# A change to a kernel

A Trainium2 kernel in raw Bass for eight cores. Each change is traced through the code before it is run; then its result is given, and at the end why.

## The inputs

From the reference program:

~~~python
D_MODEL = 1024
BATCH = 4
SEQ = 4096
DEPTH = 1
N_HEADS_A = 8
HEAD_DIM_A = 64
V_DIM_A = 2 * HEAD_DIM_A
QK_WIDTH_A = N_HEADS_A * 2 * HEAD_DIM_A
WIDTH_A = N_HEADS_A * V_DIM_A
Q_BLOCK = 128
CHUNK = 128
N_GROUPS_B = 8
GROUP_DIM_B = 128
WIDTH_B = N_GROUPS_B * GROUP_DIM_B
SECTION_SIZES = (QK_WIDTH_A, QK_WIDTH_A, WIDTH_A, WIDTH_A, WIDTH_B, WIDTH_B, WIDTH_B, D_MODEL, D_MODEL)
IN_WIDTH = 3 * QK_WIDTH_A + WIDTH_A + 3 * WIDTH_B + 2 * D_MODEL
EPS = 1e-6
SUBLN_EPS = 1e-5
NEG_INF = -1e30
def setup_inputs(seed: int = 0) -> dict:
    key = jax.random.key(seed)
    ks = jax.random.split(key, 20)
    f32 = jnp.float32
    nrm = lambda k, shp, s: jax.random.normal(k, shp, f32) * s
    return {
        "x": jax.random.normal(ks[0], (BATCH, SEQ, D_MODEL), f32),
        "norm_g": 1.0 + nrm(ks[1], (DEPTH, D_MODEL), 0.02),
        "w_in": nrm(ks[2], (DEPTH, D_MODEL, IN_WIDTH), D_MODEL ** -0.5),
        "lam_q1": nrm(ks[3], (DEPTH, HEAD_DIM_A), 0.1),
        "lam_k1": nrm(ks[4], (DEPTH, HEAD_DIM_A), 0.1),
        "lam_q2": nrm(ks[5], (DEPTH, HEAD_DIM_A), 0.1),
        "lam_k2": nrm(ks[6], (DEPTH, HEAD_DIM_A), 0.1),
        "subln_g": 1.0 + nrm(ks[7], (DEPTH, V_DIM_A), 0.02),
        "ln_b_g": 1.0 + nrm(ks[8], (DEPTH, WIDTH_B), 0.02),
        "ln_b_b": nrm(ks[9], (DEPTH, WIDTH_B), 0.02),
        "w_s": nrm(ks[10], (DEPTH, N_GROUPS_B, CHUNK, CHUNK), CHUNK ** -0.5),
        "b_s": 1.0 + nrm(ks[11], (DEPTH, N_GROUPS_B, CHUNK), 0.02),
        "w_a": nrm(ks[12], (DEPTH, WIDTH_A, D_MODEL), WIDTH_A ** -0.5),
        "w_b": nrm(ks[13], (DEPTH, WIDTH_B, D_MODEL), WIDTH_B ** -0.5),
        "w_out": nrm(ks[14], (DEPTH, D_MODEL, D_MODEL), D_MODEL ** -0.5),
        "final_g": 1.0 + nrm(ks[15], (D_MODEL,), 0.02),
    }
~~~

## The kernel

This version passes the check below. Parts that the changes do not touch are left out, as marked.

~~~python
import contextlib
import numpy as np
import ml_dtypes
import concourse.bass as bass
import concourse.mybir as mybir
from concourse.bass_utils import run_bass_kernel_spmd
F32 = mybir.dt.float32
BF16 = mybir.dt.bfloat16
I32 = mybir.dt.int32
AF = mybir.ActivationFunctionType
ALU = mybir.AluOpType
NPBF = ml_dtypes.bfloat16
D = 1024
SEQ = 4096
NB = 32
NOWN = 16
NH = 8
EPS = 1e-6
SUBLN_EPS = 1e-5
LAM_INIT = 0.8 - 0.6 * 1.0
NEG = -30000.0
VW = 130
NX = 10
NP = 4
NWB = 4
WINDOW = [2, 3, 5, 9, 16, 16, 16, 16]
C_Q, C_K, C_V, C_ZA, C_U, C_VB, C_ZB, C_GA, C_GB = [i * 1024 for i in range(9)]
NPROJ = 20
HEADS = [7, 6, 5, 4, 3, 2, 1, 0]
GRAIN = [128, 128, 256, 512, 512, 512, 512, 512]
NDJ = 16
SPAN = {128: 127, 256: 383, 512: 895}
NQUANTA = 8 * NPROJ
def head_steps(h):
    W = WINDOW[h]
# ... lines 36 to 46 left out
def bias_column(h, kind, dj):
    return (h * 3 + kind) * NDJ + dj
NBIAS = 3 * NDJ * NH
def segments(h, step):
    G, j, which, c0, c1, i_d = step
# ... lines 52 to 85 left out
def tiles():
    return [(half, tg, c4) for half in range(2) for tg in range(4) for c4 in range(4)]
def first_units():
    return [0, 1, 2, 8, 9, 10, 3, 11] + [12, 13, 14, 15] + [u for i in range(4, 8) for u in (i, 12 + i)]
def first_schedule():
    units, done, out = first_units(), 0, []
    for t in range(NB):
        groups = max(0, (t - 2) // 4)
        ready = 0
        while ready < NPROJ and (units[ready] % 4 + 4 * (4 <= units[ready] < 8 or units[ready] >= 16)) < groups:
            ready += 1
        if t >= 8:
            done = min(done + 8, 8 * ready)
        out.append(done)
    return out
# ... lines 101 to 121 left out
def build_nc():
    nc = bass.Bass("TRN2", target_bir_lowering=False)
    def din(name, shape, dt=F32):
        return nc.dram_tensor(name, list(shape), dt, kind="ExternalInput").ap()
    x_d = din("x", [SEQ, D])
    w_in_d = din("w_in", [D, 9 * D])
# ... lines 128 to 142 left out
    out_d = nc.dram_tensor("out", [NOWN * 128, D], F32, kind="ExternalOutput").ap()
# ... lines 144 to 147 left out
    def sbuf(stack, name, shape, dt):
        return stack.enter_context(nc.sbuf_tensor("sb_" + name, list(shape), dt))
    def semaphore(name):
        return es.enter_context(nc.semaphore(name))
    with es:
        psall = es.enter_context(nc.psum_tensor("psall", [128, 4096], F32))
        def bank(i):
            return psall[:, i * 512:(i + 1) * 512]
        def tbank(i):
            return bank(i).bitcast(BF16)[:, 0:1024].rearrange("p (c t) -> p c t", c=8)
# ... lines 158 to 172 left out
        fst = sbuf(es, "fst", [128, 5 * NOWN], F32)
        epsc = sbuf(es, "epsc", [128, 1], F32)
        ones = sbuf(es, "ones", [128, 128], BF16)
        with es1:
            hT_oth = sbuf(es1, "hT_oth", [128, 8, NOWN * 128], BF16)
            V, KT, QT, wQ, wK, wV = [], [], [], [], [], []
            for b_ in range(2):
                V.append(sbuf(es1, "V%d" % b_, [128, NB, VW], BF16))
                KT.append(sbuf(es1, "KT%d" % b_, [128, SEQ], BF16))
                QT.append(sbuf(es1, "QT%d" % b_, [128, NOWN * 128], BF16))
                wQ.append(sbuf(es1, "wQ%d" % b_, [128, 8, 256], BF16))
                wK.append(sbuf(es1, "wK%d" % b_, [128, 8, 256], BF16))
                wV.append(sbuf(es1, "wV%d" % b_, [128, 8, 256], BF16))
                if b_ == 0:
                    with es1a:
                        xt = [sbuf(es1a, "xt%d" % i, [128, D], F32) for i in range(NX)]
                        xs = [sbuf(es1a, "xs%d" % i, [128, D], BF16) for i in range(2)]
                        st0 = sbuf(es1a, "st0", [128, 4 * NB], F32)
                        gbc = sbuf(es1a, "gbc", [128, D], F32)
            P = [sbuf(es1, "P%d" % i, [128, 2, 512], BF16) for i in range(NP)]
# ... lines 193 to 196 left out
            tri01 = sbuf(es1, "tri01", [128, 128], F32)
            trim = sbuf(es1, "trim", [128, 128], BF16)
            bias = sbuf(es1, "bias", [128, NBIAS], F32)
            lamv = sbuf(es1, "lamv", [128, 4 * 64], F32)
            junkp = sbuf(es1, "junkp", [128, 64], F32)
        with es2:
            WB = [sbuf(es2, "wh%d" % i, [128, 8, 512], BF16) for i in range(NWB)]
            Z = sbuf(es2, "Z", [128, NOWN, D], BF16)
            YA = sbuf(es2, "YA", [128, 8, NOWN * 128], BF16)
            YB = sbuf(es2, "YB", [128, 8, NOWN * 128], BF16)
            tA = [sbuf(es2, "tA%d" % i, [128, 512], BF16) for i in range(2)]
            tB = [sbuf(es2, "tB%d" % i, [128, 512], BF16) for i in range(2)]
        MT = Z[:].rearrange("p s d -> p (s d)").rearrange("p (c t) -> p c t", c=8)
        xr = [o_n[:].rearrange("p s d -> p (s d)").bitcast(F32)[:, i * D:(i + 1) * D] for i in range(8)]
        xr += [YA[:].rearrange("p c t -> p (c t)").bitcast(F32)[:, i * D:(i + 1) * D] for i in range(8)]
        fgb = c3[:].rearrange("p g t -> p (g t)")
        s_const = semaphore("s_const")
        s_mask_c = semaphore("s_mask_c")
        s_bias = semaphore("s_bias")
        s_lamv = semaphore("s_lamv")
        s_sgc = semaphore("s_sgc")
        s_gbc = semaphore("s_gbc")
        s_x = [semaphore("s_x%d" % i) for i in range(NX)]
        s_wqkv = [[semaphore("s_w%s%d" % (c, i)) for c in "kqv"] for i in range(2)]
        s_wh = [semaphore("s_wh%d" % i) for i in range(NWB)]
        s_c2 = semaphore("s_c2")
        s_fg = semaphore("s_fg")
        s_xr = [semaphore("s_xr%d" % i) for i in range(NOWN)]
        s_out = semaphore("s_out")
        s_sq = semaphore("s_sq")
        s_ms = semaphore("s_ms")
        s_rt = semaphore("s_rt")
        s_rc = semaphore("s_rc")
        s_xs = semaphore("s_xs")
        s_tp = semaphore("s_tp")
        s_hta = semaphore("s_hta")
        s_htd = semaphore("s_htd")
        s_lamp = semaphore("s_lamp")
        s_lame = semaphore("s_lame")
        s_ssz = semaphore("s_ssz")
        s_vones = semaphore("s_vones")
        s_proj = semaphore("s_proj")
        s_pev = semaphore("s_pev")
        s_pea = semaphore("s_pea")
        s_qk = semaphore("s_qk")
        s_exp = semaphore("s_exp")
        s_pv = semaphore("s_pv")
        s_mask = semaphore("s_mask")
        s_oc = [semaphore("s_oc%d" % i) for i in range(3)]
        s_ch = semaphore("s_ch")
        s_rs = semaphore("s_rs")
        s_full = [semaphore("s_full%d" % i) for i in range(8)]
        s_empty = [semaphore("s_empty%d" % i) for i in range(8)]
        s_wsb = semaphore("s_wsb")
        s_vbs = semaphore("s_vbs")
        s_on = semaphore("s_on")
        s_vn = semaphore("s_vn")
        s_unit = semaphore("s_unit")
        s_fsq = semaphore("s_fsq")
        s_fms = semaphore("s_fms")
        s_frt = semaphore("s_frt")
        s_fo2 = semaphore("s_fo2")
        STEPS = [(p, st) for p in range(NH) for st in head_steps(HEADS[p])]
        DONE = [d for p in range(NH) for d in quanta_of(p)]
        FIRST = [sum(1 for p, _ in STEPS if p < q) for q in range(NH + 1)]
        NSTEPS = len(STEPS)
        MASKED = [sum(1 for _, s in STEPS[:n] if s[5] >= 0 and not s[2]) for n in range(NSTEPS + 1)]
        PVS = [sum(1 for _, s in STEPS[:n] if s[5] < 0 or s[2] or s[4] - s[3] > 128) for n in range(NSTEPS + 1)]
        def group_of(n):
            return 4 * STEPS[n][0] + STEPS[n][1][0]
        LAST_IN = {}
        for n, (p, (G, j, which, c0, c1, i_d)) in enumerate(STEPS):
            for i in range(c0 // 128, c1 // 128):
                for m in range(2):
                    ob = (2 * i + m) // 3
                    LAST_IN[4 * p + G, ob] = n
        USE = psum_uses()
        WSRC = [(w_in_d, C_VB), (w_in_d, C_VB + 512), (w_in_d, C_ZA), (w_in_d, C_ZA + 512),
                (w_in_d, C_U), (w_in_d, C_U + 512), (w_in_d, C_ZB), (w_in_d, C_ZB + 512),
                (w_a_d, 0), (w_in_d, C_GA), (w_a_d, 512), (w_in_d, C_GA + 512),
                (w_b_d, 0), (w_in_d, C_GB), (w_b_d, 512), (w_in_d, C_GB + 512),
                (w_out_d, 0), (w_out_d, 512)]
        LAST_OF = [("vb", hf, NOWN - 1) for hf in range(2)]
        LAST_OF += [(job, half, 3, 3) for job in ("za", "u", "zb") for half in range(2)]
        LAST_OF += [("g", br, half, 3, 3) for br in range(2) for half in range(2)]
        JOB_OF = [0, 1, 2, 3, 4, 5, 6, 7, 8, 8, 9, 9, 10, 10, 11, 11, 12, 12]
        def hT_blk(bi):
            return (hT_own, bi) if bi < NOWN else (hT_oth, bi - NOWN)
        def oreg(i, m):
            r = 2 * i + m
            return psall[:, (4 + r // 3) * 512 + (r % 3) * VW:(4 + r // 3) * 512 + (r % 3 + 1) * VW], r // 3
        FIRST_UNITS = first_units()
        def evicted(p, u):
            return NPROJ // 2 + NPROJ * (p - 1) + u + 1
        def full(eng, key):
            b, used = USE[key]
            eng.wait_ge(s_full[b], used + 1)
        def emptied(eng, key):
            b, used = USE[key]
            eng.wait_ge(s_empty[b], used + 1)
        def gate_read(eng, a):
            if a < 32:
                eng.wait_ge(s_unit, a + 1)
            else:
                br, n = divmod(a - 32, 32)
                emptied(eng, ("y", br) + tiles()[n])
        def ht_done(eng, t):
            if t % 2 == 0:
                eng.wait_ge(s_hta, t // 2 + 1)
            else:
                eng.wait_ge(s_htd, t // 2 + 1)
        def sp_program():
            e = nc.sync
            for t in range(NB):
                if t == 1:
                    e.dma_start(out=gbc[:], in_=ng_d[:].partition_broadcast(128)).then_inc(s_gbc, 16)
                    e.dma_start(out=ident[:], in_=ident_d[:, :]).then_inc(s_const, 16)
                if t == NX:
                    e.dma_start(out=sgc[:], in_=sgc_d[:, :]).then_inc(s_sgc, 16)
                    e.dma_start(out=lamv[:], in_=lam_d[:].partition_broadcast(128)).then_inc(s_lamv, 16)
                    e.dma_start(out=trim[:], in_=tri_d[:, :]).then_inc(s_mask_c, 16)
                    e.dma_start(out=bias[:], in_=bias_d[:, :]).then_inc(s_bias, 16)
                if t >= NX:
                    e.wait_ge(s_xs, t - NX + 1)
                e.dma_start(out=xt[t % NX][:], in_=x_d[t * 128:(t + 1) * 128, :]).then_inc(s_x[t % NX], 16)
            e.dma_start(out=wst[:], in_=wst_d.rearrange("g s t -> s g t")).then_inc(s_c2, 16)
            e.dma_start(out=tri01[:], in_=tri01_d[:, :]).then_inc(s_c2, 16)
# ... lines 324 to 326 left out
            full(e, ("ya", NOWN - 1))
            for s in range(8):
                e.dma_start(out=xr[s], in_=x_d[s * 128:(s + 1) * 128, :]).then_inc(s_xr[s], 16)
            e.wait_ge(s_unit, 32)
            e.dma_start(out=fgb, in_=fg_d[:].partition_broadcast(128)).then_inc(s_fg, 16)
            full(e, ("y", 0, 1, 3, 3))
            for s in range(8, NOWN):
                e.dma_start(out=xr[s], in_=x_d[s * 128:(s + 1) * 128, :]).then_inc(s_xr[s], 16)
            for s in range(NOWN):
                for hf in range(2):
                    e.wait_ge(s_fo2, 2 * s + hf + 1)
                    e.dma_start(out=out_d[s * 128:(s + 1) * 128, hf * 512:(hf + 1) * 512],
                                in_=xr[s][:, hf * 512:(hf + 1) * 512]).then_inc(s_out, 16)
            e.wait_ge(s_out, 16 * 2 * NOWN)
        def pool_program():
            e = nc.gpsimd
            def v_ones(b_):
                e.memset(V[b_][:, :, 128:129], 1.0).then_inc(s_vones, 1)
                e.memset(V[b_][:, :, 129:130], 0.0).then_inc(s_vones, 1)
            def pair_weights(pp):
                hp = HEADS[2 * pp] // 2
                for wt, c0, s_w in ((wK, C_K, 0), (wQ, C_Q, 1), (wV, C_V, 2)):
                    e.dma_start(out=wt[pp % 2][:], in_=w_in_d[:, c0 + hp * 256:c0 + (hp + 1) * 256].rearrange(
                        "(dc p) c -> p dc c", p=128)).then_inc(s_wqkv[pp % 2][s_w], 16)
            def gate_weights(n, ch):
                src, c0 = WSRC[n]
                e.dma_start(out=WB[n % NWB][:, :, ch * 256:(ch + 1) * 256],
                            in_=src[:, c0 + ch * 256:c0 + (ch + 1) * 256].rearrange(
                                "(dc p) c -> p dc c", p=128)).then_inc(s_wh[n % NWB], 16)
            v_ones(0)
            e.wait_ge(s_x[0], 16)
            pair_weights(0)
            e.wait_ge(s_hta, NOWN)
            e.wait_ge(s_htd, NOWN)
            v_ones(1)
            pair_weights(1)
            e.wait_ge(s_mask_c, 16)
            step_weights = 0
            for n, (p, (G, j, which, c0, c1, i_d)) in enumerate(STEPS):
                if n == FIRST[p] and p in (2, 4):
                    e.wait_ge(s_proj, NPROJ * p)
                    pair_weights(p // 2 + 1)
                if p == NH - 1 and step_weights < 8:
                    if step_weights == 0:
                        e.wait_ge(s_proj, NPROJ * NH)
                    gate_weights(step_weights // 2, step_weights % 2)
                    step_weights += 1
                if i_d >= 0 and not which:
                    e.wait_ge(s_exp, n + 1)
                    blk = P[n % NP][:, :, c0:c0 + 128]
                    e.tensor_tensor(out=blk, in0=blk, in1=trim[:, :].unsqueeze(1).to_broadcast([128, 2, 128]),
                                    op=ALU.mult).then_inc(s_mask, 1)
            for n in range(NWB, len(WSRC)):
                full(e, LAST_OF[JOB_OF[n - NWB]])
                for ch in range(2):
                    gate_weights(n, ch)
        def pe_program():
            e = nc.tensor
            def transposes(t):
                e.wait_ge(s_xs, t + 1)
                if t >= 4:
                    ht_done(e, t - 4)
                for dc in range(8):
                    mm = e.transpose(tbank(t % 4)[:, dc, :], xs[t % 2][:, dc * 128:(dc + 1) * 128], ident[:])
                mm.then_inc(s_tp, 1)
            def quantum(p, k):
                u, q = divmod(k, 8)
                b = 7
                if p == 0:
                    i = u
                    u = FIRST_UNITS[i]
                    b = 4 + i % 4
                    if q == 0 and i >= 4:
                        e.wait_ge(s_pea if i % 2 else s_pev, (i - 4) // 2 + 1)
                    if q == 0:
                        for t in range(4 * (u % 4), 4 * (u % 4) + 4):
                            ht_done(e, t + NOWN * (4 <= u < 8 or u >= 16))
                elif q == 0:
                    e.wait_ge(s_pev, evicted(p, u) - 1)
                w0 = HEADS[p] % 2 * 128
                wi = p // 2 % 2
                if q == 0 and p % 2 == 0 and u in (0, 8, 12):
                    e.wait_ge(s_wqkv[wi][{0: 0, 8: 1, 12: 2}[u]], 16 * (p // 4 + 1))
                if u < 12:
                    wt = wK[wi] if u < 8 else wQ[wi]
                    tg = u if u < 8 else u - 8
                    ht = hT_own if tg < 4 else hT_oth
                    lo = (tg % 4) * 512
                    mm = e.matmul(bank(b), lhsT=wt[:, q, w0:w0 + 128], rhs=ht[:, q, lo:lo + 512],
                                  start=(q == 0), stop=(q == 7))
                else:
                    b4 = q // 2
                    ht, lb = hT_blk((u - 12) * 4 + b4)
                    for dc in range(4 * (q % 2), 4 * (q % 2) + 4):
                        mm = e.matmul(bank(b)[:, b4 * 128:(b4 + 1) * 128], lhsT=ht[:, dc, lb * 128:(lb + 1) * 128],
                                      rhs=wV[wi][:, dc, w0:w0 + 128], start=(dc == 0), stop=(dc == 7))
                if q == 7:
                    mm.then_inc(s_proj, 1)
            def qk(n):
                p, (G, j, which, c0, c1, i_d) = STEPS[n]
                bi = NOWN * which + j
                if n == 0:
                    e.wait_ge(s_pev, NPROJ // 2)
                    e.wait_ge(s_pea, NPROJ // 2)
                elif n == FIRST[p]:
                    e.wait_ge(s_pev, evicted(p, 11))
                if n >= 2:
                    e.wait_ge(s_exp, n - 1)
                for m in range(2):
                    S = bank(2 * (n % 2) + m)
                    mm = e.matmul(S[:, c0:c1], lhsT=KT[p % 2][64 * m:64 * m + 64, bi * 128:(bi + 1) * 128],
                                  rhs=QT[p % 2][64 * m:64 * m + 64, G * 512 + c0:G * 512 + c1], start=True, stop=True)
                mm.then_inc(s_qk, 1)
            begun = set()
            def pv_block(n, i):
                p, (G, j, which, c0, c1, i_d) = STEPS[n]
                g = 4 * p + G
                for m in range(2):
                    reg, ob = oreg(i, m)
                    first = (g, ob) not in begun
                    begun.add((g, ob))
                    if g and first:
                        e.wait_ge(s_oc[ob], g)
                    mm = e.matmul(reg, lhsT=P[n % NP][:, m, i * 128:(i + 1) * 128], rhs=V[p % 2][:, NOWN * which + j, :],
                                  start=first, stop=False, skip_group_check=True)
                return mm
            def pv(n):
                p, (G, j, which, c0, c1, i_d) = STEPS[n]
                if n == 0:
                    e.wait_ge(s_vones, 2)
                elif n == FIRST[p]:
                    e.wait_ge(s_vones, 4)
                    e.wait_ge(s_pev, evicted(p, 19))
                if which and i_d >= 0:
                    e.wait_ge(s_mask, MASKED[n])
                    mm = pv_block(n - 1, i_d)
                if PVS[n + 1] > PVS[n]:
                    e.wait_ge(s_exp, n + 1)
                for i in range(c0 // 128, c1 // 128):
                    if which or i != i_d:
                        mm = pv_block(n, i)
                if PVS[n + 1] > PVS[n]:
                    mm.then_inc(s_pv, 1)
            e.wait_ge(s_const, 16)
            sched = first_schedule()
            for t in range(NB):
                transposes(t)
                for k in range(sched[t - 1] if t else 0, sched[t]):
                    quantum(0, k)
            for k in range(sched[-1], NQUANTA):
                quantum(0, k)
            qk(0)
            for n in range(NSTEPS):
                p = STEPS[n][0]
                if n + 1 < NSTEPS:
                    qk(n + 1)
                quanta = range(DONE[n - 1] if n > FIRST[p] else 0, DONE[n])
                late = len(quanta) and quanta[0] % 8 == 0
                if late:
                    pv(n)
# ... lines 487 to 490 left out
            def ready(key):
                b, used = USE[key]
                if used:
                    e.wait_ge(s_empty[b], used)
                elif 4 <= b < 7:
                    e.wait_ge(s_oc[b - 4], 4 * NH)
                return b
            def channel_major(key, wt, srcT, c4, tg):
                b = ready(key)
                for dc in range(8):
                    mm = e.matmul(bank(b), lhsT=wt[:, dc, c4 * 128:(c4 + 1) * 128],
                                  rhs=srcT[:, dc, tg * 512:(tg + 1) * 512], start=(dc == 0), stop=(dc == 7))
                mm.then_inc(s_full[b], 1)
            e.wait_ge(s_exp, NSTEPS)
            e.wait_ge(s_pev, evicted(NH - 1, NPROJ - 1))
            e.wait_ge(s_wsb, 1)
            for hf in range(2):
                b = ready(("rw", hf))
                e.matmul(bank(b), lhsT=ones[:], rhs=wsb[:, 4 * hf:4 * hf + 4, :], start=True, stop=True
                         ).then_inc(s_full[b], 1)
            for hf in range(2):
                e.wait_ge(s_wh[hf], 32)
                for s in range(NOWN):
                    b = ready(("vb", hf, s))
                    for dc in range(8):
                        mm = e.matmul(bank(b), lhsT=hT_own[:, dc, s * 128:(s + 1) * 128], rhs=WB[hf][:, dc, :],
                                      start=(dc == 0), stop=(dc == 7))
                    mm.then_inc(s_full[b], 1)
            for half, tg, c4 in tiles():
                if tg == 0 and c4 == 0:
                    e.wait_ge(s_wh[2 + half], 32)
                channel_major(("za", half, tg, c4), WB[2 + half], hT_own, c4, tg)
            for n, (half, tg, c4) in enumerate(tiles()):
                if tg == 0 and c4 == 0:
                    e.wait_ge(s_wh[half], 64)
                channel_major(("u", half, tg, c4), WB[half], hT_own, c4, tg)
# ... lines 527 to 533 left out
            for half, tg, c4 in tiles():
                if tg == 0 and c4 == 0:
                    e.wait_ge(s_wh[2 + half], 64)
                channel_major(("zb", half, tg, c4), WB[2 + half], hT_own, c4, tg)
# ... lines 538 to 540 left out
                for i in range(4):
                    mm = e.matmul(bank(b)[:, i * 128:(i + 1) * 128], lhsT=Z[:, 4 * tg + i, g * 128:(g + 1) * 128],
                                  rhs=wsb[:, g, :], start=True, stop=True)
                mm.then_inc(s_full[b], 1)
            for br in range(2):
                srcT = YB if br else YA
                for half, tg, c4 in tiles():
                    wy = 2 * half
                    if tg == 0 and c4 == 0:
                        e.wait_ge(s_wh[wy], 32 * (3 + br))
                        e.wait_ge(s_wh[wy + 1], 32 * (3 + br))
                    if half == 0 and c4 == 0:
                        if br:
                            e.wait_ge(s_unit, 16 + 4 * tg + 4)
                        else:
                            for s in range(4 * tg, 4 * tg + 4):
                                emptied(e, ("ya", s))
                    channel_major(("y", br, half, tg, c4), WB[wy], srcT, c4, tg)
                    channel_major(("g", br, half, tg, c4), WB[wy + 1], hT_own, c4, tg)
            e.wait_ge(s_wh[0], 160)
            e.wait_ge(s_wh[1], 160)
            for s in range(NOWN):
                e.wait_ge(s_unit, 32 + 16 + 4 * (s // 4) + 4)
                for hf in range(2):
                    b = ready(("out", hf, s))
                    for ec in range(8):
                        mm = e.matmul(bank(b), lhsT=MT[:, ec, s * 128:(s + 1) * 128], rhs=WB[hf][:, ec, :],
                                      start=(ec == 0), stop=(ec == 7))
                    mm.then_inc(s_full[b], 1)
        def act_program():
            e = nc.scalar
            def square(t):
                c4 = 4 * t
                e.wait_ge(s_x[t % NX], 16 * (t // NX + 1))
                if t:
                    e.wait_ge(s_sq, t)
                e.activation(out=junk[:], in_=xt[t % NX][:], func=AF.Square,
                             accum_out=st0[:, c4:c4 + 1]).then_inc(s_sq, 1)
            def root(t):
                c4 = 4 * t
                e.wait_ge(s_ms, t + 1)
                e.activation(out=st0[:, c4 + 2:c4 + 3], in_=st0[:, c4 + 1:c4 + 2], func=AF.Sqrt).then_inc(s_rt, 1)
            def evict(t):
                e.wait_ge(s_tp, t + 1)
                ht, lb = hT_blk(t)
                e.activation(out=ht[:, :, lb * 128:(lb + 1) * 128], in_=tbank(t % 4),
                             func=AF.Copy).then_inc(s_hta, 1)
            def proj_evict(i):
                u = FIRST_UNITS[i]
                e.wait_ge(s_proj, i + 1)
                if u < 12:
                    dst = KT if u < 8 else QT
                    lo = u * 512 if u < 8 else (u - 8) * 512
                    ins = e.activation(out=dst[0][:, lo:lo + 512], in_=bank(4 + i % 4), func=AF.Copy)
                else:
                    vg = u - 12
                    ins = e.activation(out=V[0][:, vg * 4:(vg + 1) * 4, 0:128],
                                       in_=bank(4 + i % 4).rearrange("p (b e) -> p b e", b=4), func=AF.Copy)
                ins.then_inc(s_pea, 1)
            sched = first_schedule()
            done = 0
            for i in range(NB + 4):
                if i < NB:
                    square(i)
                if 0 <= i - 1 < NB:
                    root(i - 1)
                if 0 <= i - 3 < NB and (i - 3) % 2 == 0:
                    evict(i - 3)
                units = sched[i - 4] // 8 if i >= 4 else 0
                for k in range(done, units):
                    if k % 2:
# ... lines 612 to 617 left out
            e.wait_ge(s_lamp, 2)
            e.activation(out=lamw[:, 2:4], in_=lamw[:, 0:2], func=AF.Exp).then_inc(s_lame, 1)
            e.wait_ge(s_bias, 16)
            for n, (p, step) in enumerate(STEPS):
# ... lines 622 to 624 left out
                S = psall[:, (n % 2) * 1024:(n % 2 + 1) * 1024].rearrange("p (m n) -> p m n", m=2)
                for a, b, col in segments(HEADS[p], step):
                    ex = e.activation(out=P[n % NP][:, :, a:b], in_=S[:, :, a:b], func=AF.Exp, scale=0.125,
                                      bias=bias[:, col:col + 1])
                ex.then_inc(s_exp, 1)
            for hf in range(2):
                for s in range(NOWN):
                    b, used = USE[("vb", hf, s)]
                    c1 = 2 * s + hf
                    e.wait_ge(s_full[b], used + 1)
                    e.activation(out=Z[:, s, hf * 512:(hf + 1) * 512], in_=bank(b), func=AF.Gelu_apprx_tanh,
                                 accum_out=lst[:, c1:c1 + 1]).then_inc(s_empty[b], 1)
            e.wait_ge(s_rs, 1)
            for job, dst, func in (("za", YA, AF.Silu), ("u", YB, AF.Gelu_apprx_tanh)):
                for half, tg, c4 in tiles():
                    b, used = USE[(job, half, tg, c4)]
                    e.wait_ge(s_full[b], used + 1)
                    e.activation(out=dst[:, half * 4 + c4, tg * 512:(tg + 1) * 512], in_=bank(b),
                                 func=func).then_inc(s_empty[b], 1)
            a = 0
            for key, func in [(("zb",) + x, AF.Silu) for x in tiles()] + [
                    (("g", br) + x, AF.Sigmoid) for br in range(2) for x in tiles()]:
                b, used = USE[key]
                e.wait_ge(s_full[b], used + 1)
                if a >= 2:
                    gate_read(e, a - 2)
                e.activation(out=tA[a % 2][:], in_=bank(b), func=func).then_inc(s_empty[b], 1)
                a += 1
            def final_root(s):
                e.wait_ge(s_fms, s + 1)
                e.activation(out=fst[:, 5 * s + 3:5 * s + 4], in_=fst[:, 5 * s + 2:5 * s + 3], func=AF.Sqrt,
                             scale=1.0 / D, bias=epsc[:, 0:1]).then_inc(s_frt, 1)
            for s in range(NOWN):
                for hf in range(2):
                    emptied(e, ("out", hf, s))
                    if s or hf:
                        e.wait_ge(s_fsq, 2 * s + hf)
                    e.activation(out=junk[:, 0:512], in_=xr[s][:, hf * 512:(hf + 1) * 512], func=AF.Square,
                                 accum_out=fst[:, 5 * s + hf:5 * s + hf + 1]).then_inc(s_fsq, 1)
                if s:
                    final_root(s - 1)
            final_root(NOWN - 1)
        def dve_program():
            e = nc.vector
            steps = [0]
            def then_next(ins):
                steps[0] += 1
                ins.then_inc(s_ch, 1)
                e.wait_ge(s_ch, steps[0])
            def rsqrt_magic(xin, yout, tmp):
                then_next(e.tensor_scalar(out=yout.bitcast(I32), in0=xin.bitcast(I32), scalar1=1, scalar2=None,
                                          op0=ALU.arith_shift_right))
                then_next(e.tensor_scalar(out=yout.bitcast(I32), in0=yout.bitcast(I32), scalar1=-1,
                                          scalar2=0x5f3759df, op0=ALU.mult, op1=ALU.add))
                for _ in range(3):
                    then_next(e.tensor_tensor(out=tmp, in0=yout, in1=yout, op=ALU.mult))
                    then_next(e.tensor_tensor(out=tmp, in0=tmp, in1=xin, op=ALU.mult))
                    then_next(e.tensor_scalar(out=tmp, in0=tmp, scalar1=-0.5, scalar2=1.5, op0=ALU.mult, op1=ALU.add))
                    then_next(e.tensor_tensor(out=yout, in0=yout, in1=tmp, op=ALU.mult))
            then_next(e.memset(ss_all[:], 0.0))
            then_next(e.memset(lst[:], 0.0))
            then_next(e.memset(fst[:], 0.0))
            then_next(e.memset(epsc[:], EPS))
            then_next(e.memset(ones[:], 1.0))
            e.wait_ge(s_gbc, 16)
            def mean_square(t):
                c4 = 4 * t
                e.wait_ge(s_sq, t + 1)
                e.tensor_scalar(out=st0[:, c4 + 1:c4 + 2], in0=st0[:, c4:c4 + 1], scalar1=1.0 / D, scalar2=EPS,
                                op0=ALU.mult, op1=ALU.add).then_inc(s_ms, 1)
            def normalize(t):
                c4 = 4 * t
                e.wait_ge(s_rt, t + 1)
                e.reciprocal(out=st0[:, c4 + 3:c4 + 4], in_=st0[:, c4 + 2:c4 + 3]).then_inc(s_rc, 1)
                e.wait_ge(s_rc, t + 1)
                if t >= 2:
                    e.wait_ge(s_tp, t - 1)
                e.scalar_tensor_tensor(out=xs[t % 2][:], in0=xt[t % NX][:], scalar=st0[:, c4 + 3:c4 + 4], in1=gbc[:],
                                       op0=ALU.mult, op1=ALU.mult).then_inc(s_xs, 1)
            def evict(t):
                e.wait_ge(s_tp, t + 1)
                ht, lb = hT_blk(t)
                e.tensor_copy(out=ht[:, :, lb * 128:(lb + 1) * 128], in_=tbank(t % 4)).then_inc(s_htd, 1)
            def proj_evict(p, u):
                b = 7
                e.wait_ge(s_proj, NPROJ * p + u + 1)
                if p == 0:
                    b = 4 + u % 4
                    u = FIRST_UNITS[u]
                if u < 12:
                    dst = KT if u < 8 else QT
                    lo = u * 512 if u < 8 else (u - 8) * 512
                    e.tensor_copy(out=dst[p % 2][:, lo:lo + 512], in_=bank(b)).then_inc(s_pev, 1)
                else:
                    vg = u - 12
                    e.tensor_copy(out=V[p % 2][:, vg * 4:(vg + 1) * 4, 0:128],
                                  in_=bank(b).rearrange("p (b e) -> p b e", b=4)).then_inc(s_pev, 1)
            def out_copy(g, ob, n):
                e.wait_ge(s_pv, PVS[n + 1])
                k = 2 if ob == 2 else 3
                e.tensor_copy(out=fo[g % 2][:, 3 * ob:3 * ob + k, :].rearrange("p r e -> p (r e)"),
                              in_=psall[:, (4 + ob) * 512:(4 + ob) * 512 + k * VW]).then_inc(s_oc[ob], 1)
            NPIECES = 7
            def finalize(g, k):
                h, G = HEADS[g // 4], g % 4
                maps = fo[g % 2][:].rearrange("p (i m) e -> p i m e", m=2)
                if k == 0:
                    for ob in range(3):
                        e.wait_ge(s_oc[ob], g + 1)
                    then_next(e.reciprocal(out=rl[:, 0:8], in_=fo[g % 2][:, :, 128]))
                rr = rl[:, 0:8].rearrange("p (i m) -> p i m", m=2)
                o_g = o_n[:, 4 * G:4 * G + 4, h * 128:(h + 1) * 128]
                if k == 1:
                    then_next(e.tensor_scalar(out=rl[:, 8:12], in0=rr[:, :, 1], scalar1=neglam[:, 0:1], scalar2=None,
                                              op0=ALU.mult))
                if k == 2:
                    e.tensor_tensor(out=fin[0][:], in0=maps[:, :, 0, 0:128],
                                    in1=rr[:, :, 0:1].to_broadcast([128, 4, 128]), op=ALU.mult)
                if k == 3:
                    then_next(e.tensor_tensor(out=fin[1][:], in0=maps[:, :, 1, 0:128],
                                              in1=rl[:, 8:12].unsqueeze(2).to_broadcast([128, 4, 128]), op=ALU.mult))
                if k == 4:
                    then_next(e.tensor_tensor(out=o_g, in0=fin[0][:], in1=fin[1][:], op=ALU.add))
                if k == 5:
                    then_next(e.tensor_tensor(out=fin[0][:], in0=o_g, in1=o_g, op=ALU.mult))
                if k == 6:
                    ss = ss_all[:].rearrange("p (s h) -> p s h", h=NH)
                    then_next(e.reduce_sum(out=ss[:, 4 * G:4 * G + 4, h:h + 1], in_=fin[0][:], axis=mybir.AxisListType.X))
            sched = first_schedule()
            done = 0
            for i in range(NB + 4):
                if 0 <= i - 1 < NB:
                    mean_square(i - 1)
                if 0 <= i - 2 < NB:
                    normalize(i - 2)
                if 0 <= i - 3 < NB and (i - 3) % 2 == 1:
                    evict(i - 3)
                if i == 24:
                    e.wait_ge(s_lamv, 16)
                    e.scalar_tensor_tensor(out=junkp[:, 0:64], in0=lamv[:, 0:64], scalar=1.0, in1=lamv[:, 64:128], op0=ALU.mult,
                                           op1=ALU.mult, accum_out=lamw[:, 0:1]).then_inc(s_lamp, 1)
                    e.wait_ge(s_lamp, 1)
                    e.scalar_tensor_tensor(out=junkp[:, 0:64], in0=lamv[:, 128:192], scalar=1.0, in1=lamv[:, 192:256],
                                           op0=ALU.mult, op1=ALU.mult, accum_out=lamw[:, 1:2]).then_inc(s_lamp, 1)
                units = sched[i - 4] // 8 if i >= 4 else 0
                for k in range(done, units):
                    if k % 2 == 0:
                        proj_evict(0, k)
                done = units
            for k in range(done, NPROJ):
                if k % 2 == 0:
                    proj_evict(0, k)
            e.wait_ge(s_hta, NOWN)
            e.wait_ge(s_lame, 1)
            then_next(e.tensor_tensor(out=lamw[:, 4:5], in0=lamw[:, 3:4], in1=lamw[:, 2:3], op=ALU.subtract))
            then_next(e.tensor_scalar(out=neglam[:], in0=lamw[:, 4:5], scalar1=-LAM_INIT, scalar2=None, op0=ALU.add))
            e.wait_ge(s_sgc, 16)
            then_next(e.tensor_scalar(out=sgc[:], in0=sgc[:], scalar1=1.0 - LAM_INIT, scalar2=None, op0=ALU.mult))
# ... lines 783 to 786 left out
            for n in range(NSTEPS):
                p = STEPS[n][0]
                g = group_of(n)
                for u in range(DONE[n - 1] // 8 if n > FIRST[p] else 0, DONE[n] // 8):
                    if p + 1 < NH:
                        proj_evict(p + 1, u)
# ... lines 793 to 806 left out
            then_next(e.tensor_scalar(out=ss_all[:], in0=ss_all[:], scalar1=1.0 / 128, scalar2=SUBLN_EPS, op0=ALU.mult,
                                      op1=ALU.add))
            rsqrt_magic(ss_all[:], rs_all[:], rs_tmp[:])
            e.memset(tB[0][:], 0.0).then_inc(s_rs, 1)
# ... lines 811 to 813 left out
            for hf in range(2):
                b, used = USE[("rw", hf)]
                e.wait_ge(s_full[b], used + 1)
                for g in range(4 * hf, 4 * hf + 4):
                    ins = e.scalar_tensor_tensor(out=c3[:, g, :], in0=bank(b)[:, g % 4 * 128:(g % 4 + 1) * 128],
                                                 scalar=lnb[:, g:g + 1], in1=c3[:, g, :], op0=ALU.mult, op1=ALU.add)
                ins.then_inc(s_empty[b], 1)
            for hf in range(2):
                for s in range(NOWN):
# ... lines 823 to 827 left out
                    if hf == 0:
                        o_s = o_n[:, s, :].rearrange("p (h e) -> p h e", h=NH)
                        rsb = rs_all[:, s * NH:(s + 1) * NH].unsqueeze(2).to_broadcast([128, NH, 128])
                        e.tensor_tensor(out=o_s, in0=o_s, in1=rsb, op=ALU.mult).then_inc(s_on, 1)
            then_next(e.tensor_tensor(out=mean, in0=s1v[:, :, 0], in1=s1v[:, :, 1], op=ALU.add))
            then_next(e.tensor_scalar(out=mean, in0=mean, scalar1=1.0 / D, scalar2=None, op0=ALU.mult))
            then_next(e.tensor_tensor(out=var, in0=s2v[:, :, 0], in1=s2v[:, :, 1], op=ALU.add))
            then_next(e.tensor_scalar(out=var, in0=var, scalar1=1.0 / D, scalar2=EPS, op0=ALU.mult, op1=ALU.add))
            then_next(e.tensor_tensor(out=tmp, in0=mean, in1=mean, op=ALU.mult))
            then_next(e.tensor_tensor(out=var, in0=var, in1=tmp, op=ALU.subtract))
# ... lines 838 to 840 left out
            for s in range(NOWN):
                e.tensor_scalar(out=Z[:, s, :], in0=Z[:, s, :], scalar1=lst[:, 96 + s:97 + s],
                                scalar2=lst[:, 112 + s:113 + s], op0=ALU.mult, op1=ALU.add).then_inc(s_vn, 1)
            for s in range(NOWN):
                if s % 4 == 0:
# ... lines 846 to 851 left out
            for a, (half, tg, c4) in enumerate(tiles()):
# ... lines 853 to 856 left out
                e.scalar_tensor_tensor(out=tB[0][:].rearrange("p (i t) -> p i t", i=4),
                                       in0=bank(b).rearrange("p (i t) -> p i t", i=4), scalar=lng[:, g:g + 1],
                                       in1=c3g, op0=ALU.mult, op1=ALU.add).then_inc(s_empty[b], 1)
                emptied(e, ("mix", half, tg, c4))
                y_t = YB[:, g, tg * 512:(tg + 1) * 512]
# ... lines 862 to 868 left out
            for br in range(2):
                for half, tg, c4 in tiles():
# ... lines 871 to 876 left out
                    else:
# ... lines 878 to 883 left out
                        emptied(e, ("y", 0, half, tg, c4))
                        e.tensor_tensor(out=m_t, in0=tB[n % 2][:], in1=m_t, op=ALU.add).then_inc(s_unit, 1)
                    a += 1
            def final_scale(s):
                e.wait_ge(s_frt, s + 1)
                then_next(e.reciprocal(out=fst[:, 5 * s + 4:5 * s + 5], in_=fst[:, 5 * s + 3:5 * s + 4]))
                for hf in range(2):
                    xh = xr[s][:, hf * 512:(hf + 1) * 512]
                    e.scalar_tensor_tensor(out=xh, in0=xh, scalar=fst[:, 5 * s + 4:5 * s + 5],
                                           in1=fgb[:, hf * 512:(hf + 1) * 512], op0=ALU.mult,
                                           op1=ALU.mult).then_inc(s_fo2, 1)
            e.wait_ge(s_fg, 16)
            for s in range(NOWN + 2):
                if 0 < s <= NOWN:
                    e.wait_ge(s_fsq, 2 * s)
                    e.tensor_tensor(out=fst[:, 5 * s - 3:5 * s - 2], in0=fst[:, 5 * s - 5:5 * s - 4],
                                    in1=fst[:, 5 * s - 4:5 * s - 3], op=ALU.add).then_inc(s_fms, 1)
                if s < NOWN:
                    e.wait_ge(s_xr[s], 16)
                    for hf in range(2):
                        b, used = USE[("out", hf, s)]
                        e.wait_ge(s_full[b], used + 1)
                        xh = xr[s][:, hf * 512:(hf + 1) * 512]
                        e.tensor_tensor(out=xh, in0=xh, in1=bank(b), op=ALU.add).then_inc(s_empty[b], 1)
                if s == NOWN:
                    final_scale(s - 2)
# ... lines 910 to 918 left out
def _core_order(p):
    own = [2 * s + p for s in range(NOWN)]
    oth = [2 * s + 1 - p for s in range(NOWN)]
    return own, oth
# ... lines 923 to 948 left out
        bias = np.zeros((128, NBIAS), f32)
# ... lines 950 to 962 left out
def assemble(results):
    out = np.zeros((4, SEQ, D), np.float32)
    for c in range(8):
        b, p = c // 2, c % 2
        own, _ = _core_order(p)
        r = np.asarray(results[c]["out"]).reshape(NOWN, 128, D)
        ov = out[b].reshape(NB, 128, D)
        for s, blk in enumerate(own):
            ov[blk] = r[s]
    return out
def kernel(**inputs):
    nc = build_nc()
    in_maps = make_in_maps(**inputs)
    res = run_bass_kernel_spmd(nc, in_maps, core_ids=list(range(8)))
    return assemble(res.results)
~~~

## The check

Each version is built for the chip and then run in the instruction-level simulator with its race detector on. The run must end, and the outputs must be finite and agree with the reference within bounds. A version can fail by a data race, a semaphore race, a deadlock, NaN or inf, wrong values, a read of memory that it has not written, or a refusal by the build. The simulator fills memory that was never written with NaN and refuses most reads of bytes that still belong to an earlier tile. The race detector takes semaphore waits and drains, with what follows from them, as order. Queue order serves between TensorE's matmuls and transposes, except in the row-tile case below; on another engine it does not order a compute instruction's write after an earlier compute instruction's read, whatever the distance. It also counts as data races, when nothing orders them, two engines on one PSUM bank and 32-partition quadrant, reads included; two matmuls from different row tiles of one tiling mode into one bank and quadrant; and two Pool instructions in which different Q7 cores both read or both write the same 16 partitions, the cores being counted from each operand's start partition. A wait on an engine's compute instruction covers its earlier compute instructions. Most reads of SBUF or PSUM bytes last written under another tensor's name are refused, padding included.

## Change 1, to the kernel above

~~~diff
--- before.py
+++ after.py
@@ -224,7 +224,7 @@
         s_xr = [semaphore("s_xr%d" % i) for i in range(NOWN)]
         s_out = semaphore("s_out")
         s_sq = semaphore("s_sq")
-        s_ms = semaphore("s_ms")
+        s_eps = semaphore("s_eps")
         s_rt = semaphore("s_rt")
         s_rc = semaphore("s_rc")
         s_xs = semaphore("s_xs")
@@ -348,6 +348,12 @@
                 for wt, c0, s_w in ((wK, C_K, 0), (wQ, C_Q, 1), (wV, C_V, 2)):
                     e.dma_start(out=wt[pp % 2][:], in_=w_in_d[:, c0 + hp * 256:c0 + (hp + 1) * 256].rearrange(
                         "(dc p) c -> p dc c", p=128)).then_inc(s_wqkv[pp % 2][s_w], 16)
+            def first_weights(i, second):
+                h = HEADS[1 if second else 0]
+                w0 = h % 2 * 128
+                wt, c0 = ((wK, C_K), (wQ, C_Q), (wV, C_V))[i]
+                e.dma_start(out=wt[0][:, :, w0:w0 + 128], in_=w_in_d[:, c0 + h * 128:c0 + (h + 1) * 128].rearrange(
+                    "(dc p) c -> p dc c", p=128)).then_inc(s_wqkv[0][i], 16)
             def gate_weights(n, ch):
                 src, c0 = WSRC[n]
                 e.dma_start(out=WB[n % NWB][:, :, ch * 256:(ch + 1) * 256],
@@ -355,7 +361,14 @@
                                 "(dc p) c -> p dc c", p=128)).then_inc(s_wh[n % NWB], 16)
             v_ones(0)
             e.wait_ge(s_x[0], 16)
-            pair_weights(0)
+            first_weights(0, False)
+            e.wait_ge(s_x[3], 16)
+            first_weights(1, False)
+            e.wait_ge(s_x[6], 16)
+            first_weights(2, False)
+            for i in range(3):
+                e.wait_ge(s_xs, 12 + 5 * i)
+                first_weights(i, True)
             e.wait_ge(s_hta, NOWN)
             e.wait_ge(s_htd, NOWN)
             v_ones(1)
@@ -405,8 +418,8 @@
                     e.wait_ge(s_pev, evicted(p, u) - 1)
                 w0 = HEADS[p] % 2 * 128
                 wi = p // 2 % 2
-                if q == 0 and p % 2 == 0 and u in (0, 8, 12):
-                    e.wait_ge(s_wqkv[wi][{0: 0, 8: 1, 12: 2}[u]], 16 * (p // 4 + 1))
+                if q == 0 and u in (0, 8, 12) and (p % 2 == 0 or p == 1):
+                    e.wait_ge(s_wqkv[wi][{0: 0, 8: 1, 12: 2}[u]], 16 * (p // 4 + 1 + (wi == 0 and p > 0)))
                 if u < 12:
                     wt = wK[wi] if u < 8 else wQ[wi]
                     tg = u if u < 8 else u - 8
@@ -578,8 +591,11 @@
                              accum_out=st0[:, c4:c4 + 1]).then_inc(s_sq, 1)
             def root(t):
                 c4 = 4 * t
-                e.wait_ge(s_ms, t + 1)
-                e.activation(out=st0[:, c4 + 2:c4 + 3], in_=st0[:, c4 + 1:c4 + 2], func=AF.Sqrt).then_inc(s_rt, 1)
+                if t == 0:
+                    e.wait_ge(s_eps, 1)
+                e.wait_ge(s_sq, t + 1)
+                e.activation(out=st0[:, c4 + 2:c4 + 3], in_=st0[:, c4:c4 + 1], func=AF.Sqrt, scale=1.0 / D,
+                             bias=epsc[:, 0:1]).then_inc(s_rt, 1)
             def evict(t):
                 e.wait_ge(s_tp, t + 1)
                 ht, lb = hT_blk(t)
@@ -684,14 +700,9 @@
             then_next(e.memset(ss_all[:], 0.0))
             then_next(e.memset(lst[:], 0.0))
             then_next(e.memset(fst[:], 0.0))
-            then_next(e.memset(epsc[:], EPS))
+            e.memset(epsc[:], EPS).then_inc(s_eps, 1)
             then_next(e.memset(ones[:], 1.0))
             e.wait_ge(s_gbc, 16)
-            def mean_square(t):
-                c4 = 4 * t
-                e.wait_ge(s_sq, t + 1)
-                e.tensor_scalar(out=st0[:, c4 + 1:c4 + 2], in0=st0[:, c4:c4 + 1], scalar1=1.0 / D, scalar2=EPS,
-                                op0=ALU.mult, op1=ALU.add).then_inc(s_ms, 1)
             def normalize(t):
                 c4 = 4 * t
                 e.wait_ge(s_rt, t + 1)
@@ -753,8 +764,6 @@
             sched = first_schedule()
             done = 0
             for i in range(NB + 4):
-                if 0 <= i - 1 < NB:
-                    mean_square(i - 1)
                 if 0 <= i - 2 < NB:
                     normalize(i - 2)
                 if 0 <= i - 3 < NB and (i - 3) % 2 == 1:
~~~

### Trace

1. The diff, hunk by hunk.
 - `s_ms` is removed and `s_eps` is added, so the semaphore count is unchanged.
 - `first_weights(i, second)` is added. It loads one 128-column half of `wK[0]`, `wQ[0]` or `wV[0]` and adds 16 to `s_wqkv[0][i]`.
 - `pair_weights(0)` becomes three first-half loads behind `s_x[0]`, `s_x[3]` and `s_x[6]`, then three second-half loads behind `s_xs` at 12, 17 and 22.
 - In `quantum`, the weight wait also runs for p=1, and its value gains one when `wi == 0 and p > 0`.
 - `root` reads `st0[c4]` directly with scale 1/D and bias `epsc`, behind `s_eps` and `s_sq`.
 - The `epsc` memset increments `s_eps` instead of going through `then_next`.
 - `mean_square` and its calls go.

2. `s_eps` and the `epsc` memset. The increment is attached to the memset and ACT waits for 1 before its first use as bias. `then_next` counts only its own calls, so `s_ch` stays consistent. The later `final_root` also reads `epsc` on ACT, after that same wait. DVE reaches the memset before its `s_gbc` wait, so nothing holds it back. Closed.

3. First-half columns. `HEADS[0]` is 7, so `w0` = 128 and the source is `c0 + 896` to `c0 + 1024`. The old pair load used hp=3, source `c0 + 768` to `c0 + 1024`; its upper half is the same data. The second half is head 6: `w0` = 0, source `c0 + 768` to `c0 + 896`. `quantum` reads `w0 = HEADS[p] % 2 * 128`, which is 128 for p=0 and 0 for p=1. Both match. The load casts fp32 to bf16 and is issued from GpSimd, which the Trainium skill's DMA page requires for a cast. Writes of columns 0 to 127 do not touch the p=0 reads of columns 128 to 255.

4. Semaphore totals. `s_wqkv[0][i]` gets 16 (first half), 32 (second half), then 48 from `pair_weights(2)`. `s_wqkv[1][i]` gets 16, then 32. The wait values are p=0: 16; p=1: 16·(0+1+1) = 32; p=2 with wi=1: 16; p=4 with wi=0: 16·(1+1+1) = 48; p=6 with wi=1: 32. All agree. For p=1 units run in ascending order, so u=0, 8 and 12 precede every other K, Q and V read.

5. Could Pool deadlock? The K, Q and V first halves depend only on early x loads. The second K load waits for `s_xs` 12. PE needs first-half K at t=8, already issued. No second half is needed for `s_xs` to move, since only p=1 waits for 32. No cycle. Pool's new waits on `s_x[3]` and `s_x[6]` ask for 16. The next load on each slot is issued only after `s_xs` reaches 4 or 7, which follows the complete earlier load through ACT's wait. Only the first load can meet those waits. Closed.

6. The removed `mean_square`. Its waits went with it: DVE no longer waits on `s_sq`. `normalize(t)` waits `s_rt` at t+1, whose producer `root(t)` waits `s_sq` at t+1, whose producer `square(t)` waited for the x load. So DVE's read of `xt` stays ordered after the DMA, and SP's reload behind `s_xs` stays ordered after ACT's read. `st0[c4+1]` is no longer written or read. The arithmetic is sqrt(sum/1024 + 1e-6), as before. Closed.

7. Two half loads share each `s_wqkv[0][i]`. Question: has the p=0 wait for 16 been passed before the second half starts to increment? The schedule must be run.
 `first_schedule`: t=8 gives groups 1, ready 1, done 8. t=9 stays at 8. t=10 to 13, groups 2, done 16. t=14, groups 3, ready 6, done 24. t=15: 32. t=16: 40. t=17: 48. t=18, groups 4, ready 12, done 56. t=19: 64. t=20: 72.
 In `first_units()`, u=0 is index 0 (k=0, t=8), u=8 is index 3 (k=24, t=15), and u=12 is index 8 (k=64, t=20). PE runs `transposes(t)` and then that t's quanta.

8. K, with `s_xs >= 12`. That is `normalize(11)` complete, which waited `s_tp` at 10, so `transposes(9)` is complete. The k=0 wait sits between `transposes(8)` and `transposes(9)` on PE, so it has been passed. The second K load is ordered after the wait for 16. Closed.

9. Q, with `s_xs >= 17`. That is `normalize(16)` complete, which waited `s_tp` at 15, so `transposes(14)` is complete. The Q wait for 16 stands at k=24, after `transposes(15)`. It need not have been passed. Other routes: DVE's earlier work at this point includes `evict(13)` and the eviction of unit index 0, with `sched[13]` = 16 allowing only two units. ACT's `root(16)` follows evictions and units of the same two-unit limit. None covers k=24. Pool itself does not wait for the first Q load's completion.
 So the second Q load may increment `s_wqkv[0][1]` while PE still has to wait for 16, and nothing orders the first load's sixteen increments ahead of it. The Trainium skill's DMA section says the sixteen engines finish independently and that two DMAs in flight on one semaphore can fill each other's count. The shared Pool queue is no order on completion. The wait can be met by a mixture.

10. V, with `s_xs >= 22`. `normalize(21)` waited `s_tp` at 20, so `transposes(19)` is complete; the V wait stands at k=64, after `transposes(20)`. The same gap by one transpose. The consequence is also an unproved order between the first-half write and PE's read, but its root is the ambiguous wait.

11. Remaining places. `pair_weights(2)` waits `s_proj` at `NPROJ * 2` = 40, after p=1's waits for 32, so 48 cannot intrude. `pair_weights(1)` stays behind `s_hta` and `s_htd`. Lines left out of `act_program` and `sp_program` show nothing the verdict needs.

12. Weighing. Values, shapes and progress hold, and the `root` rewrite is ordered. The faults are the Q wait, met first, and the V wait, each of which increments of two unordered DMAs can meet. In typical timing the first halves have landed long before, so values would probably be right, but the detector judges order. The forecast is a semaphore race on `s_wqkv[0][1]`; the remaining doubt is whether the detector takes two loads on one Pool queue as ordered.

Verdict before the run: it fails with a semaphore race (chance of passing: 20 in 100).

### Result

The version failed with a semaphore race.

~~~text
SemaphoreRace: Pool (I-204) increments semaphore 117:s_wq0 from 16 to 32 and is not ordered after PE (I-728)'s wait for it >= 16, which can be met by Pool (I-198) (incremented it to 16) and also by this update: on hardware the wait may pass after either.
~~~

## Trying a fix

Steps 9 and 10 found this: `s_wq0` is `s_wqkv[0][1]`, I-198 and I-204 are the two Q half loads, and I-728 is PE's wait for 16 at k=24. `s_xs` 17 proves only `transposes(14)`; 19 proves `transposes(16)`, issued after that wait. V likewise needs 24, which proves `transposes(21)`.

~~~diff
--- before.py
+++ after.py
@@ -368,5 +368,5 @@
             first_weights(2, False)
             for i in range(3):
-                e.wait_ge(s_xs, 12 + 5 * i)
+                e.wait_ge(s_xs, (12, 19, 24)[i])
                 first_weights(i, True)
             e.wait_ge(s_hta, NOWN)
~~~

`normalize(18)` and `normalize(23)` follow `s_tp` 17 and 22, whose transposes PE issues after its Q and V waits for 16. Both second loads then come after those waits; K keeps 12. All counts stay below 32, and p=0 needs only first halves, so no cycle appears. The totals 32 and 48 are unchanged. The remaining risk is a separate fault hidden behind the first, perhaps at left-out lines. Chance of passing: 91 in 100.

The patched version passed the check.

The run confirms that 19 and 24 close both waits and that no second fault was hidden; the patched version was not run on a chip. One edit carried both numbers, so neither was tested alone. It cures the fault: each increment now follows PE's wait. It gives up two tiles of lead for each of the second Q and V loads. K's 12 needed no change. The numbers rest on `first_schedule` and on the `s_tp` wait in `normalize`; another schedule may need other numbers.

## Why change 1 failed

An increment that a `>=` wait did not count is safe if it is ordered after that wait, or after the increments that the wait counted. The message asks for the first, and the Trainium skill's DMA page gives the ground: two DMAs in flight on one semaphore can fill each other's count. Before the change, `pair_weights(0)` made one load per semaphore, and the next on it followed `e.wait_ge(s_proj, NPROJ * p)` at p=2. A chip is exposed too: by that page, sixteen increments mixed from both loads could release PE onto unlanded Q weights. The long gap between the loads makes this unlikely; not run.

The trace in hindsight. Step 9 decided it. Recounted, the schedule gives 24 quanta at t=14, 32 at t=15, 64 at t=19 and 72 at t=20, so k=24 and k=64 fall where the trace put them.

Step 12's doubt, whether two loads on one Pool queue count as ordered, is settled: they do not. Step 8's closing of K holds, since the patched version keeps its 12 and passes. Step 10's V fault has the same gap; the message does not name it, and the patched version removes it through 24. Step 4's ascending p=1 units lean on `quanta_of` and on lines 487 to 490, which are left out.

To carry over. When one load is split into two DMAs on the same semaphore, check for each that the event releasing the second proves that the consumer's wait for the first count has already passed, or that the first load has landed (as for Pool's waits on `s_x[3]` and `s_x[6]`, step 5); a release one loop trip too early leaves the wait ambiguous.
